# A change to a kernel

A Trainium2 kernel in raw Bass. Each change is traced through the code before it is run; then its result is given, and at the end why.

## The inputs

From the reference program:

~~~python
D_MODEL = 1024
BATCH = 1
SEQ = 1024
DEPTH = 1
DEC_BATCH = 8
DEC_SEQ = 1
PAST_LEN = 1024
PAGE_SIZE = 128
DA_HEADS = 4
DA_QK_DIM = 64
DA_V_DIM = 2 * DA_QK_DIM
FX_HEADS = 8
FX_DIM = 64
DA_Q_COLS = DA_HEADS * 2 * DA_QK_DIM
DA_K_COLS = DA_HEADS * 2 * DA_QK_DIM
DA_V_COLS = DA_HEADS * DA_V_DIM
FX_COLS = FX_HEADS * FX_DIM
D_IN = DA_Q_COLS + DA_K_COLS + DA_V_COLS + 3 * FX_COLS + FX_HEADS
MIX_WIDTH = DA_HEADS * DA_V_DIM + FX_HEADS * FX_DIM
D_FF = 2816
CONV_W = 3
ROPE_THETA = 10000.0
Q_BLOCK = 128
NORM_EPS = 1e-6
kernel_name = "hymba_diff_fox_convffn_step"
_drawn_inputs = setup_inputs
def setup_inputs(seed: int = 0) -> dict:
    key = jax.random.key(seed)
    ks = iter(jax.random.split(key, 40))
    f32 = jnp.float32
    nrm = lambda shape, s=1.0: jax.random.normal(next(ks), shape, f32) * s
    n_pages = PAST_LEN // PAGE_SIZE
    n_pool = (DEC_BATCH * n_pages * 5) // 4
    perm = jax.random.permutation(next(ks), n_pool)[:DEC_BATCH * n_pages]
    page_table = perm.reshape(DEC_BATCH, n_pages).astype(jnp.int32)
    return {
        "x_prompt": nrm((BATCH, SEQ, D_MODEL)),
        "x_sample": nrm((DEC_BATCH, DEC_SEQ, D_MODEL)),
        "cache_diff_k": nrm((DEPTH, n_pool, PAGE_SIZE, DA_HEADS, 2 * DA_QK_DIM)),
        "cache_diff_v": nrm((DEPTH, n_pool, PAGE_SIZE, DA_HEADS, DA_V_DIM)),
        "cache_fox_k": nrm((DEPTH, n_pool, PAGE_SIZE, FX_HEADS, FX_DIM)),
        "cache_fox_v": nrm((DEPTH, n_pool, PAGE_SIZE, FX_HEADS, FX_DIM)),
        "cache_fox_logf": jax.nn.log_sigmoid(3.0 + nrm((DEPTH, n_pool, PAGE_SIZE, FX_HEADS))),
        "state_ffn_conv": nrm((DEPTH, DEC_BATCH, CONV_W - 1, D_FF)),
        "page_table": page_table,
        "attn_pre_g": 1.0 + nrm((DEPTH, D_MODEL), 0.02),
        "w_in": nrm((DEPTH, D_MODEL, D_IN), D_MODEL ** -0.5),
        "b_f": 3.0 + nrm((DEPTH, FX_HEADS), 0.1),
        "lam_q1": nrm((DEPTH, DA_QK_DIM), 0.1),
        "lam_k1": nrm((DEPTH, DA_QK_DIM), 0.1),
        "lam_q2": nrm((DEPTH, DA_QK_DIM), 0.1),
        "lam_k2": nrm((DEPTH, DA_QK_DIM), 0.1),
        "subln_g": 1.0 + nrm((DEPTH, DA_V_DIM), 0.02),
        "w_o": nrm((DEPTH, MIX_WIDTH, D_MODEL), MIX_WIDTH ** -0.5),
        "attn_post_g": 1.0 + nrm((DEPTH, D_MODEL), 0.02),
        "ffn_pre_g": 1.0 + nrm((DEPTH, D_MODEL), 0.02),
        "w_gate": nrm((DEPTH, D_MODEL, D_FF), D_MODEL ** -0.5),
        "w_up": nrm((DEPTH, D_MODEL, D_FF), D_MODEL ** -0.5),
        "conv_w": nrm((DEPTH, CONV_W, D_FF), CONV_W ** -0.5),
        "conv_b": nrm((DEPTH, D_FF), 0.02),
        "w_down": nrm((DEPTH, D_FF, D_MODEL), D_FF ** -0.5),
        "ffn_post_g": 1.0 + nrm((DEPTH, D_MODEL), 0.02),
    }
def setup_inputs(seed=0):
    import zlib
    import numpy as np
    out = dict(_drawn_inputs(seed))
    spreads = {}
    factors = {'lam_q2': 8.0,
     'subln_g': 3.59,
     'attn_post_g': 3.51,
     'ffn_pre_g': 2.781,
     'conv_b': 5.025,
     'ffn_post_g': 16.997,
     'cache_fox_logf': 2.99}
    for name, (base, spread) in spreads.items():
        noise = np.random.default_rng([zlib.crc32(name.encode()), seed]).standard_normal(out[name].shape)
        drawn = base * np.exp(spread * noise) if base else spread * noise
        out[name] = __import__('jax').numpy.asarray(drawn.astype(out[name].dtype))
    for name, factor in factors.items():
        out[name] = (out[name] * factor).astype(out[name].dtype)
    return out
~~~

## The kernel

This version passes the check below. Parts that the changes do not touch are left out, as marked.

~~~python
import math
from contextlib import ExitStack
import numpy as np
import concourse.bass as bass
from concourse import mybir
F32 = mybir.dt.float32
F32R = mybir.dt.float32r
BF16 = mybir.dt.bfloat16
I32 = mybir.dt.int32
ALU = mybir.AluOpType
ACT = mybir.ActivationFunctionType
AX = mybir.AxisListType.X
P = 128
D = 1024
KC = D // P
SEQ = 1024
NT = SEQ // P
DB = 8
TOK = SEQ + DB
THIRD = TOK // 3
PAGES = 8
PAST = PAGES * P
NPOOL = DB * PAGES * 5 // 4
MAPS = 8
HD = 64
GRP = MAPS * HD
FF = 2816
FC = FF // P
EPS = 1e-6
LAM_INIT = 0.8 - 0.6 * math.exp(0.0)
SCALE = HD ** -0.5
NEG = -1e37
THETA = 10000.0
LO_ROW = 32
QA, KA, QF, KF, VA, VF = range(6)
BLOCK_COL = {QA: 0, KA: 512, VA: 1024, QF: 1536, KF: 2048, VF: 2560}
ORDER = [QA, QF, KA, KF, VA, VF]
F_COL = 3072
C_ID, C_MASK, C_SUFFIX, C_ONES, C_HM, C_SELB, C_SIGN, C_ROPE, C_SELH = (
    0, 128, 256, 384, 512, 1024, 1032, 1040, 1040 + 9 * P)
C_END = C_SELH + MAPS * P
# ... lines 42 to 61 left out
        at = C_ROPE + t * P
# ... lines 63 to 70 left out
    def __init__(self, nc, base):
        self.nc, self.base, self.n, self.made = nc, base, 0, {}
    def at(self, off, name, cols, dt=F32):
        assert off + (2 if dt == BF16 else 4) * cols <= 212800, (name, off + 4 * cols)
        key = (off, name, cols, dt)
        if key not in self.made:
            self.made[key] = self._make(off, name, cols, dt)
        return self.made[key]
    def _make(self, off, name, cols, dt):
        self.n += 1
        return self.nc.alloc_sbuf_tensor_at(f"{name}_{self.n}", [P, cols], dt, offset=self.base + off)
def view(tensor, **dims):
    names = list(dims)
    return tensor[:, :].rearrange("p (%s) -> p %s" % (" ".join(names), " ".join(names)),
                             **{n: dims[n] for n in names[:-1]})
HT_BYTES = 4 * KC * TOK
R_HI, R_LO = 0, HT_BYTES
R_ID = 2 * HT_BYTES + 512
R_SMALL = R_ID + 512
R_F = R_SMALL + 256
R_PT = R_F + 864
R_OS = R_SMALL + 1408
R_FREE = R_OS + 4 * D
R_LF = R_OS + 1024
R_OT = 4 * (12 * SEQ + 4 * SEQ)
R_WO = R_FREE + 4 * NT * D
R_ZS = R_FREE + 4 * (4 * KC * GRP + 6 * GRP + 6 * GRP + (NT + 1) * P + KC * P)
R_SCORES = R_ZS + 4 * (6 * GRP + 8 * GRP)
R_ROPE = R_ZS - 4 * (KC * P + (NT + 1) * P)
R_TMP = R_ROPE - 8 * GRP
def project(nc, io, place):
# ... lines 102 to 107 left out
    w_lo = view(place.at(o, "w_lo", 2 * KC * GRP, F32R), s=2, k=KC, n=GRP); o += 8 * KC * GRP
    RAW = 3
    raw = view(place.at(o, "w_raw", RAW * 2 * GRP), s=RAW, k=2, n=GRP); o += 4 * RAW * 2 * GRP
    zst = view(place.at(o, "z_stage", 2 * GRP), s=2, n=GRP); o += 8 * GRP
    zraw = view(place.at(o, "z_raw", 2 * GRP), s=2, n=GRP); o += 8 * GRP
    tmp = view(place.at(o, "rope_tmp", 2 * GRP), s=2, n=GRP); o += 8 * GRP
    rope = view(place.at(o, "rope", (NT + 1) * P), t=NT + 1, n=P); o += 4 * (NT + 1) * P
    hsp = view(place.at(o, "h_sample", KC * P, F32R), k=KC, m=P); o += 4 * KC * P
    assert o == R_ZS
    zs = view(place.at(o, "z_sample", 6 * GRP), g=6, n=GRP); o += 4 * 6 * GRP
    KP = 4
    kpage = view(place.at(o, "k_page", KP * 2 * GRP), s=KP, n=2 * GRP)
    XS = 2
    x_sb = view(place.at(o, "x", XS * D), s=XS, n=D)
    xn = view(place.at(o + 8 * D, "xn", 2 * D), s=2, n=D)
    g_bc = place.at(o + 24 * D, "g_bc", D); o += 4 * KP * 2 * GRP
    assert o == R_SCORES
    scores = place.at(o, "scores", DB * PAGES * 16); o += 4 * DB * PAGES * 16
    qbc = view(place.at(o, "q_bc", 2 * 2 * GRP), s=2, n=2 * GRP); o += 16 * GRP
    small = place.at(R_SMALL, "small", 64)
    ssq, ms, rstd, expo, b_f = (small[:, 9 * n:9 * n + 9] for n in range(5))
    b_f = b_f[:, 0:MAPS]
    f_sb = place.at(R_F, "f_tmp", 3 * (NT + 1) * MAPS)
    junk = scores
    ptab = io["pt_sb"]
    w_v = io["w_in"].rearrange("(k p) n -> p k n", p=P)
    sem = lambda n: io["ctx"].enter_context(nc.semaphore("a_" + n))
    consts_in, ssq_done, ms_done, rstd_done = map(sem, ["consts_in", "ssq_done", "ms_done", "rstd_done"])
    x_in = [sem(f"x_in{s}") for s in range(XS)]
    xn_done, tr_done, hi_done, lo_done = map(sem, ["xn_done", "tr_done", "hi_done", "lo_done"])
    raw_in = [sem(f"raw_in{s}") for s in range(RAW)]
    w_hi_done, w_lo_done, proj_done, evac, rope_step = map(sem, ["w_hi_done", "w_lo_done", "proj_done", "evac", "rope_step"])
    z_done, z_copy = map(sem, ["z_done", "z_copy"])
    stored = [sem("stored0"), sem("stored1")]
    zs_stored, qs_stored = map(sem, ["zs_stored", "qs_stored"])
    qbc_in = [sem("qbc_in0"), sem("qbc_in1")]
    kp_in = [sem(f"kp_in{s}") for s in range(KP)]
    mult_done, red_done, zeroed = map(sem, ["mult_done", "red_done", "zeroed"])
    lf_in = sem("lf_in")
    io["loads_through"] = [(s, 32 * (DB * PAGES // KP)) for s in kp_in] + [(s, 16 * (24 // RAW)) for s in raw_in]
    lf = view(place.at(R_LF, "lf_pages", DB * PAGES * MAPS), g=DB * PAGES, h=MAPS)
    f_prod, ft_done = map(sem, ["f_prod", "ft_done"])
    f_in, wf_done, f_done, f_step, f_stored = map(sem, ["f_in", "wf_done", "f_done", "f_step", "f_stored"])
    PS = io["PS"]
    wf_hi = w_hi[:, 1, 0, 0:KC * MAPS].rearrange("p (k n) -> p k n", n=MAPS)
    wf_lo = w_lo[:, 1, 0, 0:KC * MAPS].rearrange("p (k n) -> p k n", n=MAPS)
    ft = qbc[0:MAPS, :, :].rearrange("p s n -> p (s n)")[:, 0:TOK]
    wf_raw = tmp[:, 0, 0:KC * MAPS].rearrange("p (k n) -> p k n", n=MAPS)
    NS = NT + 1
    steps = [(i, t) for i in range(6) for t in range(NS)]
    is_rope = lambda i, t: ORDER[i] in (QA, KA)
    uses_zraw = lambda i, t: is_rope(i, t) or t == NT
    zr_count = [0]
# ... lines 161 to 165 left out
    pages_at = {}
    per = -(-DB * PAGES // ((6 - PG0) * NS))
    for n in range(DB * PAGES):
        pages_at.setdefault((PG0 + n // per // NS, n // per % NS), []).append(n)
    with nc.Block() as block:
        @block.sync
        def _(sp):
            def load_x(t):
                if t >= XS:
                    sp.wait_ge(xn_done, t - XS + 1)
                n = P if t < NT else DB
                src = io["x"][t * P:t * P + P, :] if t < NT else io["xs"]
                sp.dma_start(x_sb[0:n, t % XS, :], src).then_inc(x_in[t % XS], 16)
            load_x(0)
            sp.dma_start(g_bc[:, :], io["attn_pre_g"].to_broadcast([P, D])).then_inc(consts_in, 16)
            sp.dma_start(ident[:, :], io["consts"][:, C_ID:C_ID + P]).then_inc(consts_in, 16)
            load_x(1)
            sp.dma_start(wf_raw, w_v[:, :, F_COL:F_COL + MAPS]).then_inc(f_in, 16)
            sp.dma_start(b_f, io["b_f"].to_broadcast([P, MAPS])).then_inc(f_in, 16)
            sp.dma_start(ptab[0:1, :], io["page_table"]).then_inc(consts_in, 16)
            sp.dma_start(rope[:, :, :], io["consts"][:, C_ROPE:C_SELH].rearrange("p (t n) -> p t n", n=P)).then_inc(consts_in, 16)
            def load_w(q):
                i, pair = divmod(q, 4)
                if q >= RAW:
                    sp.wait_ge(w_lo_done, q - RAW + 1)
                c = BLOCK_COL[ORDER[i]]
                sp.dma_start(raw[:, q % RAW, :, :], w_v[:, 2 * pair:2 * pair + 2, c:c + GRP]).then_inc(raw_in[q % RAW], 16)
            for t in range(XS, NS):
                load_x(t)
                if t < XS + RAW:
                    load_w(t - XS)
            for q in range(RAW, 16):
                load_w(q)
            sp.wait_ge(z_done, zr_count[PG0 * NS])
            for n, g in enumerate((QA, QF)):
                sp.dma_start(io["qs_dram"][:, n * GRP:n * GRP + GRP], zs[0:DB, g, :]).then_inc(qs_stored, 16)
            sp.wait_ge(qs_stored, 32)
            def load_page(g):
                b, n = divmod(g, PAGES)
                if n == 0:
                    if b >= 2:
                        sp.wait_ge(mult_done, (b - 1) * PAGES)
                    sp.dma_start(qbc[:, b % 2, :], io["qs_dram"][b:b + 1, :].to_broadcast([P, 2 * GRP])).then_inc(qbc_in[b % 2], 16)
                if g >= KP:
                    sp.wait_ge(red_done, g - KP + 1)
                page = sp.value_load(ptab[0:1, g:g + 1], min_val=0, max_val=NPOOL - 1)
                for kind, cache in enumerate((io["c_dk"], io["c_fk"])):
                    sp.dma_start(kpage[:, g % KP, kind * GRP:(kind + 1) * GRP],
                                 cache[bass.ds(page * P, P), :]).then_inc(kp_in[g % KP], 16)
            sp.wait_ge(consts_in, 64)
            q = 16
            for i, t in steps[PG0 * NS:]:
                while q < 24 and ((q - RAW) // 4 - 1, (q - RAW) % 4) < (i, t):
                    load_w(q)
                    q += 1
                for g in pages_at.get((i, t), []):
# ... lines 222 to 226 left out
            load_value_page = value_pages(io, place)[-1]
            for g in range(VP_EARLY):
                load_value_page(sp, g)
            sp.wait_ge(lf_in, 16 * DB * PAGES)
# ... lines 231 to 233 left out
        def _(pool):
# ... lines 235 to 238 left out
            for t in range(NS):
                n = P if t < NT else DB
                pool.wait_ge(ssq_done, t + 1)
                pool.tensor_scalar(ms[0:n, t:t + 1], ssq[0:n, t:t + 1], 1.0 / D, EPS, ALU.mult, ALU.add).then_inc(ms_done, 1)
                pool.wait_ge(ms_done, t + 1)
                pool.tensor_tensor(rstd[0:n, t:t + 1], ms[0:n, t:t + 1], expo[0:n, t:t + 1], ALU.pow).then_inc(rstd_done, 1)
            pool.wait_ge(consts_in, 64)
            with pool.Fori(0, DB * PAGES) as g:
# ... lines 247 to 249 left out
                b = g // PAGES
                if g % PAGES == 0:
                    pool.wait_ge(qbc_in[b % 2], 16 * (b // 2 + 1))
                pool.wait_ge(kp_in[g % KP], 32 * (g // KP + 1))
                pool.tensor_tensor(kpage[:, g % KP, :], kpage[:, g % KP, :], qbc[:, b % 2, :], ALU.mult).then_inc(mult_done, 1)
        @block.scalar
        def _(act):
            def square(t):
                n = P if t < NT else DB
                act.wait_ge(x_in[t % XS], 16 * (t // XS + 1))
                if t:
                    act.wait_ge(ssq_done, t)
                act.activation(junk[0:n, :], x_sb[0:n, t % XS, :], ACT.Square, accum_out=ssq[0:n, t:t + 1]).then_inc(ssq_done, 1)
            def hi_part(t):
                n = P if t < NT else DB
                for half in range(2):
                    act.wait_ge(tr_done, 2 * t + half + 1)
                    src = PS[:, 4 + 2 * (t % 2) + half, 0:4 * n].rearrange("p (k n) -> p k n", n=n)
                    dst = (ht_hi[:, 4 * half:4 * half + 4, t * P:t * P + n] if t < NT else
                           hsp[:, 4 * half:4 * half + 4, 0:n])
                    if t == NT:
                        act.wait_ge(zeroed, 2)
                        act.activation(ht_hi[:, 4 * half:4 * half + 4, SEQ:], src, ACT.Copy).then_inc(hi_done, 1)
                    act.activation(dst, src, ACT.Copy).then_inc(hi_done, 1)
            def w_split(q):
                i, pair = divmod(q, 4)
                act.wait_ge(raw_in[q % RAW], 16 * (q // RAW + 1))
                if i >= 2:
                    act.wait_ge(proj_done, NS * (i - 1))
                if i == 1:
                    act.wait_ge(f_prod, 1)
                act.activation(w_hi[:, i % 2, 2 * pair:2 * pair + 2, :], raw[:, q % RAW, :, :], ACT.Copy).then_inc(w_hi_done, 1)
            square(0)
            square(1)
            act.wait_ge(f_in, 32)
            act.activation(wf_hi, wf_raw, ACT.Copy).then_inc(wf_done, 1)
            for t in range(2, NS):
                square(t)
                hi_part(t - 2)
                if 4 <= t < 4 + RAW:
                    w_split(t - 4)
            hi_part(NT - 1)
# ... lines 292 to 295 left out
            pending = None
            for j, (i, t) in enumerate(steps):
                blk = ORDER[i]
                act.wait_ge(proj_done, j + 1)
# ... lines 300 to 314 left out
                    def pending(i=i, t=t, j=j, slot=slot, blk=blk):
                        if is_rope(i, t):
                            act.wait_ge(z_done, zr_count[j + 1])
                        else:
                            act.wait_ge(evac, j + 1)
                        dst = (io["q_dram"][t * P:(t + 1) * P, (blk == QF) * GRP:(blk == QF) * GRP + GRP]
                               if blk in (QA, QF) else out_of[blk][t * P:(t + 1) * P, :])
                        act.dma_start(dst, zst[:, slot, :]).then_inc(stored[slot], 16)
                elif blk in outs_of:
                    def pending(i=i, blk=blk):
                        act.wait_ge(z_done, zr_count[(i + 1) * NS])
                        act.dma_start(outs_of[blk], zs[0:DB, blk, :]).then_inc(zs_stored, 16)
# ... lines 327 to 342 left out
        def _(dve):
# ... lines 344 to 350 left out
                    if t < NT:
                        hi, dst = ht_hi_f[:, sl, t * P:t * P + n], ht_lo[:, sl, t * P:t * P + n]
                    else:
                        hi, dst = hsp[:, sl, 0:n].bitcast(F32), hsp[:, sl, LO_ROW:LO_ROW + n]
                    if t == NT:
                        dve.tensor_tensor(ht_lo[:, sl, SEQ:], src, ht_hi_f[:, sl, SEQ:], ALU.subtract)
                    dve.tensor_tensor(dst, src, hi, ALU.subtract).then_inc(lo_done, 1)
            def norm(t):
                n = P if t < NT else DB
                dve.wait_ge(rstd_done, t + 1)
                if t >= 2:
                    dve.wait_ge(tr_done, 2 * t - 2)
                dve.scalar_tensor_tensor(xn[0:n, t % 2, :], x_sb[0:n, t % XS, :], rstd[0:n, t:t + 1], g_bc[0:n, :],
                                         ALU.mult, ALU.mult).then_inc(xn_done, 1)
            norm(0)
            norm(1)
            for t in range(2, NS):
                norm(t)
                lo_part(t - 2)
            lo_part(NT - 1)
            lo_part(NT)
            dve.wait_ge(wf_done, 1)
            dve.tensor_tensor(wf_lo, wf_raw, wf_hi.bitcast(F32), ALU.subtract).then_inc(wf_done, 1)
            def w_split(q):
                i, pair = divmod(q, 4)
                dve.wait_ge(w_hi_done, q + 1)
                sl = (slice(None), i % 2, slice(2 * pair, 2 * pair + 2), slice(None))
                dve.tensor_tensor(w_lo[sl], raw[:, q % RAW, :, :], w_hi[sl].bitcast(F32), ALU.subtract).then_inc(w_lo_done, 1)
            for q in range(4):
                w_split(q)
            rs = 0
            fs = 0
            for j, (i, t) in enumerate(steps):
                blk = ORDER[i]
                n = P if t < NT else DB
# ... lines 386 to 441 left out
        def _(pe):
            pe.wait_ge(consts_in, 64)
            for t in range(NS):
                n = P if t < NT else DB
                pe.wait_ge(xn_done, t + 1)
                for half in range(2):
                    if t >= 2:
                        pe.wait_ge(lo_done, 2 * (t - 2) + half + 1)
                    for k in range(4):
                        c = (4 * half + k) * P
                        ins = pe.transpose(PS[:, 4 + 2 * (t % 2) + half, k * n:k * n + n], xn[0:n, t % 2, c:c + P], ident[0:n, 0:n])
                    ins.then_inc(tr_done, 1)
            pe.wait_ge(lo_done, 2 * NS)
            pe.wait_ge(wf_done, 2)
            for i in range(3):
                for k in range(KC):
                    for n, (w, a) in enumerate(((wf_hi, ht_hi), (wf_lo, ht_hi), (wf_hi, ht_lo))):
                        ins = pe.matmul(PS[0:MAPS, 4 + i, 0:THIRD], w[:, k, :], a[:, k, i * THIRD:(i + 1) * THIRD],
                                        start=(k == 0 and n == 0), stop=(k == KC - 1 and n == 2))
            ins.then_inc(f_prod, 1)
            for j, (i, t) in enumerate(steps):
                if t == 0:
                    pe.wait_ge(w_lo_done, 4 * (i + 1))
# ... lines 465 to 469 left out
                for k in range(KC):
                    for n, (a, w) in enumerate(parts):
                        at = a[:, k, t * P:(t + 1) * P] if t < NT else a[:, k, :]
                        ins = pe.matmul(PS[:, j % 4, :], at, w[:, i % 2, k, :], start=(n == 0 and k == 0),
                                        stop=(n == len(parts) - 1 and k == KC - 1))
                ins.then_inc(proj_done, 1)
                if j == 1:
                    pe.wait_ge(ft_done, 1)
                    for u in range(NS):
                        n = P if u < NT else DB
                        ins = pe.transpose(PS[0:n, 7, u * MAPS:(u + 1) * MAPS], ft[:, u * P:u * P + n], ident[0:MAPS, 0:MAPS])
                    ins.then_inc(f_done, 1)
VP_PLACES = ([R_FREE + 8 * GRP * s for s in range(4)]
             + [R_FREE + 4 * (4 * KC * GRP) + 8 * GRP * s for s in range(3)]
             + [8 * GRP * s for s in range(4)] + [R_WO + 4 * (4 + s) * D for s in range(4)])
VP, VP_EARLY = len(VP_PLACES), 7
def value_pages(io, place):
    slots = [place.at(at, f"v_page{s}", 2 * GRP) for s, at in enumerate(VP_PLACES)]
    if "vp_in" not in io:
        io["vp_in"] = [(io["ctx"].enter_context(io["nc"].semaphore(f"d_vp_in{s}")), 0) for s in range(VP_EARLY + 1)] + io["loads_through"]
    vp_in = io["vp_in"]
    def slot(g):
        return slots[g % VP][:, :]
    def load(sp, g):
        page = sp.value_load(io["pt_sb"][0:1, g:g + 1], min_val=0, max_val=NPOOL - 1)
        for kind, cache in enumerate((io["c_dv"], io["c_fv"])):
            sp.dma_start(slot(g)[:, kind * GRP:(kind + 1) * GRP], cache[bass.ds(page * P, P), :]).then_inc(vp_in[g % VP][0], 16)
    return slot, vp_in, load
def decode_constants(io, place):
    consts = place.at(R_ROPE, "consts", C_ROPE - C_SUFFIX)
    lamv = view(place.at(R_TMP, "lam_vectors", 6 * HD), v=6, n=HD)
    if "d_consts_in" not in io:
        io["d_consts_in"] = io["ctx"].enter_context(io["nc"].semaphore("d_consts_in"))
    def load(sp):
        sp.dma_start(consts[:, :], io["consts"][:, C_SUFFIX:C_ROPE]).then_inc(io["d_consts_in"], 16)
        for n, name in enumerate(("lam_q1", "lam_k1", "lam_q2", "lam_k2")):
            sp.dma_start(lamv[:, n, :], io[name].to_broadcast([P, HD])).then_inc(io["d_consts_in"], 16)
    return consts, lamv, io["d_consts_in"], load
def attention_inputs(io, place):
# ... lines 509 to 516 left out
    if "b_load_in" not in io:
        io["b_load_in"] = [io["ctx"].enter_context(io["nc"].semaphore(f"b_{n}")) for n in ("load_in0", "load_in1", "consts_in")]
    *load_in, consts_in = io["b_load_in"]
    def load_constants(sp):
        sp.dma_start(craw, io["consts"][:, C_ID:C_ID + 2 * P]).then_inc(consts_in, 16)
        sp.dma_start(selraw, io["consts"][:, C_SELH:C_SELH + MAPS * P]).then_inc(consts_in, 16)
    def load_unit(sp, u, parts=(0, 1, 2)):
        q, c, kc = io["q_dram"], u * P, u % 4 * P
        k, v = (io["o_dk"], io["o_dv"]) if u < 4 else (io["o_fk"], io["o_fv"])
        k_q_v = ((qk[:, u % 2, 0, :, :], k, kc), (qk[:, u % 2, 1, :, :], q, c), (vr[:, u % 2, :, :], v, kc))
        for dst, src, at in [k_q_v[n] for n in parts]:
            sp.dma_start(dst, src[:, at:at + P].rearrange("(t p) c -> p t c", p=P)).then_inc(load_in[u % 2], 16)
    return qk, vr, probs, asum, craw, selraw, load_in, consts_in, load_constants, load_unit
def decode(nc, io, place):
# ... lines 531 to 537 left out
    small = place.at(R_SMALL, "small", 64)
    vpage, vp_in, load_value_page = value_pages(io, place)
    o = 4 * 4 * 2 * GRP
    epad = view(place.at(o, "e_pad", 2 * DB * PAGES * HD), k=2, g=DB * PAGES, c=HD); o += 8 * DB * PAGES * HD
# ... lines 542 to 557 left out
    PS = io["PS"]
    DOUT, FB, MT, MC, NM, LC, OD, OF = (PS[:, n, :] for n in (0, 1, 2, 3, 4, 5, 6, 7))
    mx, mxc, l_r, coef, lam = (cols[:, n:n + 1] for n in range(5))
    lsum = cols[:, 6:8]
    sem = lambda n: io["ctx"].enter_context(nc.semaphore("d_" + n))
# ... lines 563 to 567 left out
    with nc.Block() as block:
        @block.sync
        def _(sp):
            for g in range(VP_EARLY, DB * PAGES):
                if g >= VP:
                    sp.wait_ge(v_used, g - VP + 1)
                load_value_page(sp, g)
            load_constants, load_unit = attention_inputs(io, place)[-2:]
            load_constants(sp)
            for u in range(2):
                load_unit(sp, u, (0, 1))
            sp.wait_ge(v_used, DB * PAGES)
            for u in range(2):
                load_unit(sp, u, (2,))
        @block.gpsimd
        def _(pool):
            pool.memset(epad[:, :, :, :], 0.0).then_inc(zeroed, 1)
        @block.scalar
        def _(act):
            act.wait_ge(lam_step, 3)
            act.activation(lsum, lsum, ACT.Exp).then_inc(lam_step, 1)
            act.wait_ge(v_step, io["D_SUB"])
            act.activation(scores[:, :], scores[:, :], ACT.Exp).then_inc(e_done, 1)
            act.wait_ge(v_step, io["D_PN"])
            act.activation(npad[0:DB, :], npad[0:DB, :], ACT.Exp).then_inc(e_done, 1)
            act.wait_ge(zeroed, 1)
            act.wait_ge(e_done, 2)
            for b in range(DB):
                act.activation(epad[:, 1, b * PAGES:(b + 1) * PAGES, b * MAPS:(b + 1) * MAPS], sc5[:, 1, b, :, :], ACT.Copy).then_inc(padded, 1)
# ... lines 597 to 599 left out
            def step(ins):
                ins.then_inc(v_step, 1)
                count[0] += 1
                dve.wait_ge(v_step, count[0])
# ... lines 604 to 664 left out
        def _(pe):
# ... lines 666 to 683 left out
            pe.wait_ge(padded, 2 * DB)
            for k, g in enumerate((VA, VF)):
                pe.matmul(DOUT[k * HD:(k + 1) * HD, :], npad[0:DB, k * HD:(k + 1) * HD], zs[0:DB, g, :], start=True, stop=False,
                          skip_group_check=True)
            for g in range(DB * PAGES):
                loaded, before = vp_in[g % VP]
                pe.wait_ge(loaded, before + 32 * (g // VP + 1))
                for k in range(2):
                    ins = pe.matmul(DOUT[k * HD:(k + 1) * HD, :], epad[:, k, g, :], vpage(g)[:, k * GRP:(k + 1) * GRP],
# ... lines 693 to 698 left out
def output_weights(place):
    parts = (("wo_raw", R_WO, F32), ("wo_hi", R_WO + 4 * KC * D, F32R), ("wo_lo", R_WO, F32R))
    return [view(place.at(at, name, KC * D, dt), k=KC, n=D) for name, at, dt in parts]
def attend(nc, io, place):
# ... lines 703 to 729 left out
    PS = io["PS"]
    sem = lambda n: io["ctx"].enter_context(nc.semaphore("b_" + n))
# ... lines 732 to 735 left out
    NPREP = 4
    qk_done, max_step, max_done, exp_done, a_step, a_ready, pv_done, o_done = map(
        sem, ["qk_done", "max_step", "max_done", "exp_done", "a_step", "a_ready", "pv_done", "o_done"])
    UNITS = 8
    jobs = [(u, 2 * g + t, maps) for u in range(UNITS) for g in range(NT // 2)
            for maps in ([(0, 1)] if u < 4 else [(0,), (1,)]) for t in range(2)]
    NJ = len(jobs)
    first_job = [8 * u if u < 4 else 32 + 16 * (u - 4) for u in range(UNITS + 1)]
    maps_before = [0]
    for _, _, maps in jobs:
        maps_before.append(maps_before[-1] + len(maps))
    probs_slot = lambda J, k: 2 * (J % 2) + k if jobs[J][0] < 4 else J % 4
    blocks_of = lambda t: [(c, min(4, t + 1 - c)) for c in range(0, t + 1, 4)]
    def prep_at(J):
        u = jobs[J][0]
        n = J - first_job[u]
        every = (first_job[u + 1] - first_job[u]) // NPREP
        return None if u + 1 == UNITS or n % every else n // every
    t_end, p_end, nb = [0] * NJ, [NPREP] + [0] * (UNITS - 1), NPREP
    for J in range(NJ + 2):
# ... lines 756 to 758 left out
        if J >= 2:
            nb += len(blocks_of(jobs[J - 2][1]))
            t_end[J - 2] = nb
    s_bank, s_free = [], []
    at, last_in = 0, [0] * 4
    for J, (_, t, maps) in enumerate(jobs):
        for _ in maps:
            w = t // 4 + 1
            s_bank.append(at)
            s_free.append(max(last_in[at:at + w]))
            last_in[at:at + w] = [len(s_bank)] * w
            at = (at + w) % 4
    def s_psum(M, n):
        return PS[:, s_bank[M]:s_bank[M] + -(-n // 512), :].rearrange("p b c -> p (b c)")[:, 0:n]
    with nc.Block() as block:
        @block.sync
        def _(sp):
            for u in range(2, UNITS):
                sp.wait_ge(t_done, p_end[u - 2])
                sp.wait_ge(v_ready, u - 1)
                load_unit(sp, u)
            for s in (1, 0):
                if s == 0:
                    sp.wait_ge(t_done, p_end[UNITS - 1])
                sp.dma_start(wo_raw[:, 4 * s:4 * s + 4, :], io["w_o"].rearrange("(k p) n -> p k n", p=P)[:, 4 * s:4 * s + 4, :]).then_inc(wo_in, 16)
            sp.wait_ge(wo_in, 32)
# ... lines 785 to 803 left out
        def _(act):
# ... lines 805 to 825 left out
            def v_hi(u):
                act.wait_ge(load_in[u % 2], 16 * 3 * (u // 2 + 1))
                if u >= 2:
                    act.wait_ge(pv_done, first_job[u - 1] // 2)
                act.activation(vh[:, u % 2, :, :], vr[:, u % 2, :, :], ACT.Copy).then_inc(v_hi_done, 1)
            def evac(G):
                w = P if jobs[2 * G][0] < 4 else HD
                act.wait_ge(pv_done, G + 1)
                if G:
                    act.wait_ge(ot_done, G)
                act.activation(ot[0:w, :, :].rearrange("p q n -> p (q n)"), PS[0:w, 7, 0:2 * P], ACT.Copy).then_inc(pv_copy, 1)
# ... lines 837 to 839 left out
            for J in range(NJ + 3):
# ... lines 841 to 851 left out
                if J < NJ:
                    u, t, maps = jobs[J]
                    for m in maps:
                        M = maps_before[J] + (m if u < 4 else 0)
# ... lines 856 to 864 left out
                        act.activation(probs[:, probs_slot(J, k), 0:n], s_psum(M, n),
                                       ACT.Exp, bias=stat[:, J % 8, k:k + 1], scale=SCALE,
                                       accum_out=stat[:, J % 8, 2 + k:3 + k]).then_inc(exp_done, 1)
                    if J - first_job[u] == 4 and u + 1 < UNITS:
                        v_hi(u + 1)
# ... lines 870 to 872 left out
        def _(dve):
            b = 0
            steps = [0, 0, 0]
            def step(n, s, ins):
                ins.then_inc(s, 1)
                steps[n] += 1
                dve.wait_ge(s, steps[n])
# ... lines 880 to 886 left out
            def prep_lo(n, u):
                nonlocal b
                kind, half = divmod(n, 2)
                dve.wait_ge(t_hi, b + 1)
                cols = slice(half * 512, (half + 1) * 512)
                for m in range(2):
                    src = PS[m * HD:(m + 1) * HD, 4 + b % 3, :]
                    dst, high = ((ks[HD:, u % 2, m, cols], ks[0:HD, u % 2, m, cols]), (ql[0:HD, u % 2, m, cols], qh[0:HD, u % 2, m, cols]))[kind]
                    ins = dve.tensor_tensor(dst, src, high.bitcast(F32), ALU.subtract)
                ins.then_inc(t_lo, 1)
                b += 1
            for n in range(NPREP):
                prep_lo(n, 0)
            def rows_out(G):
                u, t, maps = jobs[2 * G]
                w = P if u < 4 else HD
                c = u * P + (0 if u < 4 else maps[0] * HD)
                dve.wait_ge(ot_done, G + 1)
                for half in range(2):
                    dve.tensor_scalar(o_all[:, t + half, c:c + w], PS[:, 7, (2 + half) * P:(2 + half) * P + w],
                                      stat[:, (2 * G + half) % 8, 4:5], None, ALU.mult).then_inc(o_done, 1)
            for J in range(NJ + 4):
# ... lines 909 to 919 left out
                if J < NJ:
                    u, t, maps = jobs[J]
                    n = (t + 1) * P
                    for m in maps:
                        M = maps_before[J] + (m if u < 4 else 0)
# ... lines 925 to 947 left out
        def _(pe):
# ... lines 949 to 953 left out
            def bank():
                if b >= 3:
                    pe.wait_ge(t_lo, b - 2)
                return PS[:, 4 + b % 3, :]
            def prep(n, u):
                nonlocal b
                kind, half = divmod(n, 2)
                if n == 0:
                    pe.wait_ge(load_in[u % 2], 16 * 3 * (u // 2 + 1))
                dst = bank()
                for c in range(4):
                    ins = pe.transpose(dst[:, c * P:(c + 1) * P], qk_rows[:, u % 2, kind, 4 * half + c, :], ident[:, :])
                ins.then_inc(t_done, 1)
                b += 1
            def qk(J):
# ... lines 969 to 972 left out
                for m in maps:
                    M = maps_before[J] + (m if u < 4 else 0)
# ... lines 975 to 1005 left out
            def pv(G):
# ... lines 1007 to 1015 left out
                for k in range(t + 2):
                    for n, (v, x) in enumerate(((vh, ath), (vh, atl), (vl, ath))):
                        ins = pe.matmul(PS[0:w, 7, 0:2 * P], v[:, u % 2, k, c:c + w], x[:, G % 2, k, :],
                                        start=(k == 0 and n == 0), stop=(k == t + 1 and n == 2))
                ins.then_inc(pv_done, 1)
            def turn_back(G):
                w = P if jobs[2 * G][0] < 4 else HD
                pe.wait_ge(pv_copy, G + 1)
                for half in range(2):
                    ins = pe.transpose(PS[:, 7, (2 + half) * P:(2 + half) * P + w], ot[0:w, half, :], ident[0:w, 0:w])
                ins.then_inc(ot_done, 1)
# ... lines 1027 to 1040 left out
WR = 3
GATE_BANKS, UP_BANKS = (2, 3, 4), (0, 1, 5)
def ffn_product(pe, PS, bank, w_hi, w_lo, ht_hi, ht_lo, slot, i):
    for k in range(KC):
        for n, (w, a) in enumerate(((w_hi, ht_hi), (w_hi, ht_lo), (w_lo, ht_hi))):
            ins = pe.matmul(PS[:, bank, 0:THIRD], w[:, slot, k, :], a[:, k, i * THIRD:(i + 1) * THIRD],
                            start=(k == 0 and n == 0), stop=(k == KC - 1 and n == 2))
    return ins
def ffn_weights(io, place):
# ... lines 1050 to 1054 left out
    if "gu" not in io:
        io["gu"] = [io["ctx"].enter_context(io["nc"].semaphore("e_" + n)) for n in ("raw_in0", "raw_in1", "gu_hi", "gu_lo")]
    *raw_in, gu_hi, gu_lo = io["gu"]
    def load(sp, q):
        w = io[("w_gate", "w_up")[q % 2]].rearrange("(k p) n -> p k n", p=P)
        sp.dma_start(raw[:, q % 2, :, :], w[:, :, q // 2 * P:(q // 2 + 1) * P]).then_inc(raw_in[q % 2], 16)
    def split_hi(act, q):
        act.wait_ge(raw_in[q % 2], 16 * (q // 2 + 1))
        act.activation(w_hi[:, q % WR, :, :], raw[:, q % 2, :, :], ACT.Copy).then_inc(gu_hi, 1)
    def split_lo(pool, q):
        pool.wait_ge(gu_hi, q + 1)
        pool.tensor_tensor(w_lo[:, q % WR, :, :], raw[:, q % 2, :, :], w_hi[:, q % WR, :, :].bitcast(F32), ALU.subtract).then_inc(gu_lo, 1)
    return w_hi, w_lo, gu_lo, load, split_hi, split_lo
def merge(nc, io, place):
# ... lines 1069 to 1078 left out
    h = place.at(o, "h", D); o += 4 * D
    junk = view(place.at(o, "squares", 2 * D), s=2, n=D); o += 8 * D
    g_post = place.at(o, "g_post", D); o += 4 * D
    g_pre = place.at(o, "g_pre", D); o += 4 * D
# ... lines 1083 to 1085 left out
    PS = io["PS"]
    sem = lambda n: io["ctx"].enter_context(nc.semaphore("c_" + n))
    sub_in, consts_in, consts_done, zeroed, w_hi_done, w_lo_done = map(sem, ["sub_in", "consts_in", "consts_done", "zeroed", "w_hi_done", "w_lo_done"])
    x_in = [sem("x_in0"), sem("x_in1")]
    x2_stored = [sem("x2_stored0"), sem("x2_stored1")]
    a_sq, a_rstd, a_norm, pool_step, t_done, t_hi, t_lo, b_done = map(
# ... lines 1092 to 1094 left out
    NS = NT + 1
# ... lines 1096 to 1107 left out
    A, Y, X = 0, 16, 20
    with nc.Block() as block:
        @block.sync
        def _(sp):
# ... lines 1112 to 1114 left out
            for t in range(NS + 1):
# ... lines 1116 to 1119 left out
                if t < NS:
                    if t >= 2:
                        sp.wait_ge(x2_done, t - 1)
                    src = io["x"][t * P:(t + 1) * P, :] if t < NT else io["xs"]
                    sp.dma_start(xr[0:rows(t), t % 2, :], src).then_inc(x_in[t % 2], 16)
                if t >= 1:
                    u = t - 1
# ... lines 1127 to 1131 left out
        def _(pool):
            n_step = 0
            def rstd(t, cs, width, done):
                nonlocal n_step
                n = rows(t)
                pool.tensor_scalar(st[0:n, 1, cs], st[0:n, 0, cs], 1.0 / width, EPS, ALU.mult, ALU.add).then_inc(pool_step, 1)
                n_step += 1
                pool.wait_ge(pool_step, n_step)
                pool.tensor_tensor(st[0:n, 2, cs], st[0:n, 1, cs], st[0:n, 3, cs], ALU.pow).then_inc(done, 1)
            pool.memset(st[:, 3, :], -0.5).then_inc(zeroed, 1)
            pool.wait_ge(zeroed, 1)
            def a_stat(v):
                pool.wait_ge(a_sq, 4 * v + 4)
                rstd(v, slice(A + 4 * (v % 4), A + 4 * (v % 4) + 4), P, a_rstd)
            for v in range(3):
                a_stat(v)
            for u in range(NS):
                pool.wait_ge(y_sq, u + 1)
                rstd(u, slice(Y + u % 2, Y + u % 2 + 1), D, y_rstd)
                if u + 3 < NS:
                    a_stat(u + 3)
                pool.wait_ge(x2_sq, u + 1)
                rstd(u, slice(X + u % 2, X + u % 2 + 1), D, x2_rstd)
                if NT - 2 <= u < NT:
                    split_ffn_lo(pool, u - (NT - 2))
        @block.scalar
        def _(act):
            b = 0
            def hi(t):
                nonlocal b
                n = rows(t)
                for half in range(2):
                    act.wait_ge(t_done, b + 1)
                    src = PS[:, 4 + b % 4, 0:4 * n].rearrange("p (k n) -> p k n", n=n)
                    act.activation(ht_hi[:, 4 * half:4 * half + 4, t * P:t * P + n], src, ACT.Copy).then_inc(t_hi, 1)
                    b += 1
            def a_squares(v):
                n = rows(v)
                for k in range(4):
                    c = A + 4 * (v % 4) + k
                    if v >= 4 and k == 0:
                        act.wait_ge(a_norm, 4 * (v - 3))
                    if v or k:
                        act.wait_ge(a_sq, 4 * v + k)
                    act.activation(junk[0:n, 1, 0:P], attn(v)[:, k * P:(k + 1) * P], ACT.Square, accum_out=st[0:n, 0, c:c + 1]).then_inc(a_sq, 1)
            for v in range(2):
                a_squares(v)
# ... lines 1179 to 1183 left out
            for t in range(NS + 1):
                u = t - 1
                if u >= 0:
# ... lines 1187 to 1190 left out
                    if u >= 2:
                        act.wait_ge(y_scaled, u - 1)
                    act.activation(junk[0:n, 0, :], y_of(u), ACT.Square, accum_out=st[0:n, 0, Y + u % 2:Y + u % 2 + 1]).then_inc(y_sq, 1)
                if t + 1 < NS:
                    hi(t + 1)
                if u >= 0:
# ... lines 1197 to 1200 left out
                    if u >= 2:
                        act.wait_ge(h_done, u - 1)
                    act.activation(junk[0:n, 0, :], x2[0:n, u % 2, :], ACT.Square, accum_out=st[0:n, 0, X + u % 2:X + u % 2 + 1]).then_inc(x2_sq, 1)
                    hi(u)
                    if NT - 2 <= u < NT:
                        split_ffn_hi(act, u - (NT - 2))
        @block.vector
        def _(dve):
            b = 0
            def lo(t):
                nonlocal b
                n = rows(t)
                for half in range(2):
                    dve.wait_ge(t_hi, b + 1)
                    src = PS[:, 4 + b % 4, 0:4 * n].rearrange("p (k n) -> p k n", n=n)
                    sl = (slice(None), slice(4 * half, 4 * half + 4), slice(t * P, t * P + n))
                    dve.tensor_tensor(ht_lo[sl], src, ht_hi[sl].bitcast(F32), ALU.subtract).then_inc(t_lo, 1)
                    b += 1
            def norm_attn(v):
                n = rows(v)
                dve.wait_ge(a_rstd, v + 1)
                for k in range(4):
                    c = A + 4 * (v % 4) + k
                    head = attn(v)[:, k * P:(k + 1) * P]
                    dve.scalar_tensor_tensor(head, head, st[0:n, 2, c:c + 1], g_sub[0:n, :], ALU.mult, ALU.mult).then_inc(a_norm, 1)
# ... lines 1226 to 1236 left out
            for t in range(NS + 1):
# ... lines 1238 to 1242 left out
                if u >= 0:
# ... lines 1244 to 1250 left out
                    dve.wait_ge(y_scaled, u + 1)
                    dve.wait_ge(x_in[u % 2], 16 * (u // 2 + 1))
                    dve.tensor_tensor(row, row, xr[0:m, u % 2, :], ALU.add).then_inc(x2_done, 1)
                    dve.wait_ge(x2_done, u + 1)
# ... lines 1255 to 1260 left out
        def _(pe):
            b = 0
            def turn(t, src):
                nonlocal b
                n = rows(t)
                for half in range(2):
                    if b >= 4:
                        pe.wait_ge(t_lo, b - 3)
                    for k in range(4):
                        c = (4 * half + k) * P
                        ins = pe.transpose(PS[:, 4 + b % 4, k * n:k * n + n], src[:, c:c + P], ident[0:n, 0:n])
                    ins.then_inc(t_done, 1)
                    b += 1
            for t in range(-1, NS + 1):
# ... lines 1275 to 1277 left out
                if 0 <= t < NS:
# ... lines 1279 to 1281 left out
                    for half in range(2):
                        for k in range(KC):
                            if t == 0 and half == 0:
                                pe.wait_ge(w_lo_done, k + 1)
                            for n, (a, w) in enumerate(((ht_hi, w_hi), (ht_hi, w_lo), (ht_lo, w_hi))):
                                ins = pe.matmul(PS[0:rows(t), 2 * (t % 2) + half, :], a[:, k, t * P:t * P + rows(t)],
                                                w[:, k, half * 512:half * 512 + 512],
# ... lines 1289 to 1299 left out
def ffn(nc, io, place):
# ... lines 1301 to 1312 left out
    GW = TOK + 8
    gb = view(place.at(o, "gate", 2 * GW), s=2, t=GW); o += 8 * GW
    cbuf = view(place.at(o, "conv", 2 * TOK), s=2, t=TOK); o += 8 * TOK
    NR = 2 * DB + 4
# ... lines 1317 to 1325 left out
    OS = 4
# ... lines 1327 to 1331 left out
    PS = io["PS"]
    sem = lambda n: io["ctx"].enter_context(nc.semaphore("e_" + n))
# ... lines 1334 to 1337 left out
    def wd_parts(g):
        return (wd_hi, wd_lo) if g < NG - 1 else (wd_last_hi, wd_last_lo)
# ... lines 1340 to 1346 left out
    NG = FC // 2
    NS = NT + 1
    PER = 3 * KC
# ... lines 1350 to 1352 left out
    EARLY = sum(third_of(t) < 2 for t in range(NS))
    FIRST = sum(third_of(t) < 1 for t in range(NS))
    def out_ready(engine, t):
        if t < EARLY:
            engine.wait_ge(out_early, t + 1)
        else:
            engine.wait_ge(out_late, t - EARLY + 1)
    def down_halves(f):
        return [] if f < 2 else [2 * (f - 2), 2 * (f - 2) + 1]
    with nc.Block() as block:
# ... lines 1363 to 1368 left out
            def load_unit(q):
                sp.wait_ge(gu_lo, q - 1)
                load_weights(sp, q)
            def load_down(q):
                if q >= 2:
                    sp.wait_ge(wdl, q - 1)
                sp.dma_start(wd_raw[:, q % 2, :], io["w_down"][q // 2 * P:(q // 2 + 1) * P, q % 2 * 512:q % 2 * 512 + 512]).then_inc(wd_in[q % 2], 16)
# ... lines 1376 to 1431 left out
        def _(act):
            def hi_unit(q):
                if q >= WR:
                    r = q - WR
                    act.wait_ge((gate_done, up_done)[r % 2], r // 2 + 1)
                split_hi(act, q)
# ... lines 1438 to 1475 left out
            for t in range(NS):
                n = rows(t)
                act.wait_ge(t_done, t + 1)
                if t:
                    act.wait_ge(y_sq, t)
                act.activation(sq[0:n, :], y_of(t), ACT.Square, accum_out=stat[0:n, 0, t:t + 1]).then_inc(y_sq, 1)
        @block.vector
        def _(dve):
            def norm(t):
                n = rows(t)
                dve.wait_ge(y_rstd, t + 1)
                if t >= OS:
                    dve.wait_ge(stored[t % OS], 16 * (t // OS))
                dve.scalar_tensor_tensor(out[0:n, t % OS, :], y_of(t), stat[0:n, 2, t:t + 1], g_post[0:n, :], ALU.mult, ALU.mult).then_inc(n_done, 1)
                if t >= EARLY:
                    dve.wait_ge(n_done, t + 1)
                    dve.wait_ge(x2_in[t % OS], 16 * (t // OS + 1))
                    dve.tensor_tensor(out[0:n, t % OS, :], out[0:n, t % OS, :], xr[0:n, t % OS, :], ALU.add).then_inc(out_late, 1)
# ... lines 1494 to 1535 left out
            def unit(q):
                f, up = divmod(q, 2)
                s = q % WR
                pe.wait_ge(gu_lo, q + 1)
                for i in range(3):
                    if f:
                        pe.wait_ge((g_evac, mul_done)[up], 3 * (f - 1) + i + 1)
                    if q == 0 and i < 2:
                        continue
                    ins = ffn_product(pe, PS, (GATE_BANKS, UP_BANKS)[up][i], w_hi, w_lo, ht_hi, ht_lo, s, i)
                ins.then_inc((gate_done, up_done)[up], 1)
# ... lines 1547 to 1602 left out
_SHAPES = {
# ... lines 1604 to 1611 left out
_OUTS = [("y", (1, SEQ, D)), ("ys", (DB, 1, D)), ("o_dk", (1, 1, SEQ, 4, P)), ("o_dv", (1, 1, SEQ, 4, P)),
# ... lines 1613 to 1616 left out
_FLAT = {"y": (SEQ, D), "ys": (DB, D), "o_dk": (SEQ, GRP), "o_dv": (SEQ, GRP), "o_fk": (SEQ, GRP),
         "o_fv": (SEQ, GRP), "o_flf": (SEQ, MAPS), "o_conv": (2, FF), "o_sdk": (DB, GRP), "o_sdv": (DB, GRP),
         "o_sfk": (DB, GRP), "o_sfv": (DB, GRP), "o_sflf": (DB, MAPS), "o_sconv": (DB, 2, FF)}
_ALIAS = {"x": "x_prompt", "xs": "x_sample", "c_dk": "cache_diff_k", "c_dv": "cache_diff_v",
          "c_fk": "cache_fox_k", "c_fv": "cache_fox_v", "c_lf": "cache_fox_logf"}
def build(nc, io):
    with ExitStack() as ctx:
        io["ctx"], io["nc"] = ctx, nc
        place = Place(nc, 16544)
        io["PS"] = ctx.enter_context(nc.psum_tensor("PS", [P, 8, 512], F32))
        io["pt_sb"] = nc.alloc_sbuf_tensor_at("pt_sb", [1, DB * PAGES], I32, offset=place.base + R_PT)
        io["q_dram"] = nc.dram_tensor("q_dram", (SEQ, 2 * GRP), F32).ap()
        io["qs_dram"] = nc.dram_tensor("qs_dram", (DB, 2 * GRP), F32).ap()
        io["x2_dram"] = nc.dram_tensor("x2_dram", (TOK, D), F32).ap()
        io.update(D_PADS=6, D_M1=12, D_DIAG=15, D_SUB=18, D_PN=20, D_L=24, D_GATED=28)
        for phase in PHASES:
            phase(nc, io, place)
PHASES = [project, decode, attend, merge, ffn]
def kernel(**inputs):
# ... lines 1636 to 1638 left out
    arrays, io = {}, {}
    for name, shape in _SHAPES.items():
        a = np.ascontiguousarray(inputs[name]).reshape(shape)
        arrays[f"in_{name}"] = a
        io[name] = nc.dram_tensor(f"in_{name}", a.shape, mybir.dt.from_np(a.dtype), kind="ExternalInput").ap()
    consts = shape_constants()
    arrays["in_consts"] = consts
    io["consts"] = nc.dram_tensor("in_consts", consts.shape, F32, kind="ExternalInput").ap()
    for short, name in _ALIAS.items():
        io[short] = io[name]
    for name, _ in _OUTS:
        io[name] = nc.dram_tensor(f"out_{name}", _FLAT[name], F32, kind="ExternalOutput").ap()
# ... lines 1651 to 1654 left out
~~~

## The check

Each version is built for the chip and then run in the instruction-level simulator with its race detector on. The run must end, and the outputs must be finite and agree with the reference within bounds. A version can fail by a data race, a semaphore race, a deadlock, NaN or inf, wrong values, a read of memory that it has not written, or a refusal by the build. The simulator fills memory that was never written with NaN and refuses most reads of bytes that still belong to an earlier tile. The race detector takes semaphore waits and drains, with what follows from them, as order. Queue order serves between TensorE's matmuls and transposes, except in the row-tile case below; on another engine it does not order a compute instruction's write after an earlier compute instruction's read, whatever the distance. It also counts as data races, when nothing orders them, two engines on one PSUM bank and 32-partition quadrant, reads included; two matmuls from different row tiles of one tiling mode into one bank and quadrant; and two Pool instructions in which different Q7 cores both read or both write the same 16 partitions, the cores being counted from each operand's start partition. A wait on an engine's compute instruction covers its earlier compute instructions. Most reads of SBUF or PSUM bytes last written under another tensor's name are refused, padding included.

## Change 1, to the kernel above

~~~diff
--- before.py
+++ after.py
@@ -117,8 +117,8 @@
     zs = view(place.at(o, "z_sample", 6 * GRP), g=6, n=GRP); o += 4 * 6 * GRP
     KP = 4
     kpage = view(place.at(o, "k_page", KP * 2 * GRP), s=KP, n=2 * GRP)
-    XS = 2
-    x_sb = view(place.at(o, "x", XS * D), s=XS, n=D)
+    x_sb = [place.at(at, f"x{n}", D) for n, at in enumerate((o, o + 4 * D, R_TMP - 16 * GRP, R_TMP - 8 * GRP))]
+    XS = len(x_sb)
     xn = view(place.at(o + 8 * D, "xn", 2 * D), s=2, n=D)
     g_bc = place.at(o + 24 * D, "g_bc", D); o += 4 * KP * 2 * GRP
     assert o == R_SCORES
@@ -145,6 +145,7 @@
     mult_done, red_done, zeroed = map(sem, ["mult_done", "red_done", "zeroed"])
     lf_in = sem("lf_in")
     io["loads_through"] = [(s, 32 * (DB * PAGES // KP)) for s in kp_in] + [(s, 16 * (24 // RAW)) for s in raw_in]
+    io["loads_through"] = [(x_in[n], 16 * len(range(n, NT + 1, XS))) for n in range(XS)] + io["loads_through"]
     lf = view(place.at(R_LF, "lf_pages", DB * PAGES * MAPS), g=DB * PAGES, h=MAPS)
     f_prod, ft_done = map(sem, ["f_prod", "ft_done"])
     f_in, wf_done, f_done, f_step, f_stored = map(sem, ["f_in", "wf_done", "f_done", "f_step", "f_stored"])
@@ -175,11 +176,13 @@
                     sp.wait_ge(xn_done, t - XS + 1)
                 n = P if t < NT else DB
                 src = io["x"][t * P:t * P + P, :] if t < NT else io["xs"]
-                sp.dma_start(x_sb[0:n, t % XS, :], src).then_inc(x_in[t % XS], 16)
+                sp.dma_start(x_sb[t % XS][0:n, :], src).then_inc(x_in[t % XS], 16)
             load_x(0)
             sp.dma_start(g_bc[:, :], io["attn_pre_g"].to_broadcast([P, D])).then_inc(consts_in, 16)
             sp.dma_start(ident[:, :], io["consts"][:, C_ID:C_ID + P]).then_inc(consts_in, 16)
             load_x(1)
+            load_x(2)
+            load_x(3)
             sp.dma_start(wf_raw, w_v[:, :, F_COL:F_COL + MAPS]).then_inc(f_in, 16)
             sp.dma_start(b_f, io["b_f"].to_broadcast([P, MAPS])).then_inc(f_in, 16)
             sp.dma_start(ptab[0:1, :], io["page_table"]).then_inc(consts_in, 16)
@@ -192,8 +195,8 @@
                 sp.dma_start(raw[:, q % RAW, :, :], w_v[:, 2 * pair:2 * pair + 2, c:c + GRP]).then_inc(raw_in[q % RAW], 16)
             for t in range(XS, NS):
                 load_x(t)
-                if t < XS + RAW:
-                    load_w(t - XS)
+                if t >= NS - RAW:
+                    load_w(t - (NS - RAW))
             for q in range(RAW, 16):
                 load_w(q)
             sp.wait_ge(z_done, zr_count[PG0 * NS])
@@ -259,7 +262,7 @@
                 act.wait_ge(x_in[t % XS], 16 * (t // XS + 1))
                 if t:
                     act.wait_ge(ssq_done, t)
-                act.activation(junk[0:n, :], x_sb[0:n, t % XS, :], ACT.Square, accum_out=ssq[0:n, t:t + 1]).then_inc(ssq_done, 1)
+                act.activation(junk[0:n, :], x_sb[t % XS][0:n, :], ACT.Square, accum_out=ssq[0:n, t:t + 1]).then_inc(ssq_done, 1)
             def hi_part(t):
                 n = P if t < NT else DB
                 for half in range(2):
@@ -360,7 +363,7 @@
                 dve.wait_ge(rstd_done, t + 1)
                 if t >= 2:
                     dve.wait_ge(tr_done, 2 * t - 2)
-                dve.scalar_tensor_tensor(xn[0:n, t % 2, :], x_sb[0:n, t % XS, :], rstd[0:n, t:t + 1], g_bc[0:n, :],
+                dve.scalar_tensor_tensor(xn[0:n, t % 2, :], x_sb[t % XS][0:n, :], rstd[0:n, t:t + 1], g_bc[0:n, :],
                                          ALU.mult, ALU.mult).then_inc(xn_done, 1)
             norm(0)
             norm(1)
@@ -486,7 +489,7 @@
 def value_pages(io, place):
     slots = [place.at(at, f"v_page{s}", 2 * GRP) for s, at in enumerate(VP_PLACES)]
     if "vp_in" not in io:
-        io["vp_in"] = [(io["ctx"].enter_context(io["nc"].semaphore(f"d_vp_in{s}")), 0) for s in range(VP_EARLY + 1)] + io["loads_through"]
+        io["vp_in"] = [(io["ctx"].enter_context(io["nc"].semaphore(f"d_vp_in{s}")), 0) for s in range(VP - len(io["loads_through"]))] + io["loads_through"]
     vp_in = io["vp_in"]
     def slot(g):
         return slots[g % VP][:, :]
~~~

### Trace

1. Hunks in order.
 - `x_sb` becomes a list of four [128, 1024] tensors, at `o`, `o + 4 * D`, `R_TMP - 16 * GRP` and `R_TMP - 8 * GRP`. `XS` becomes 4.
 - `loads_through` gains four leading entries `(x_in[n], 16 * len(range(n, NT + 1, XS)))`.
 - `load_x` indexes the list, and `load_x(2)` and `load_x(3)` are added before the `wf_raw` load.
 - The loop over t = 4..8 issues `load_w(t - 6)` for t = 6, 7, 8.
 - `square` and `norm` index the list.
 - `vp_in` makes `VP - len(io["loads_through"])` new semaphores instead of 8.

2. Addresses. HT_BYTES = 4·8·1032 = 33024. R_ID = 66560, R_SMALL = 67072, R_OS = 68480, R_FREE = 72576. R_ZS = 72576 + 98816 = 171392, R_ROPE = 171392 − 8704 = 162688, R_TMP = 158592. From the `o` chain closed by `assert o == R_ZS`: `w_raw` is 138112..150400, `z_stage` 150400..154496, `z_raw` 154496..158592, `rope_tmp` 158592..162688. `x0` is 183680..187776 and `x1` is 187776..191872, the old bytes, with `xn` starting at 191872. `x2` covers exactly `z_stage` and `x3` exactly `z_raw`. Neither touches `w_raw` or `wf_raw`, which lies in `rope_tmp`. The assertion limit of 212800 is far from both.

3. Can `zst` or `zraw` be written while `x2` or `x3` is still needed? Both hold outputs of the projection, whose results exist only after `proj_done`. The exact writing lines are left out, but the printed step loop begins with `act.wait_ge(proj_done, j + 1)`. PE issues no projection before `pe.wait_ge(lo_done, 2 * NS)`. The 18th `lo_done` comes from `lo_part(NT)`, which DVE runs after `norm(8)`, so every DVE read of x is covered. `norm(8)` waited for `rstd_done` 9, hence `ssq_done` 9, hence all nine squares. A writer on ACT or DVE is therefore ordered after reads on either engine through semaphores, without leaning on its own queue order. The last DMA into `x2` (t = 6) and `x3` (t = 7) was awaited by its square. After that the bytes are written and read under the `z_stage` and `z_raw` names, so no stale-name read follows.

4. Reuse of x slots. t = 0..3 load at once into slots 0..3. t = 4 waits `xn_done` ≥ 1, t = 6 waits ≥ 3, t = 8 waits ≥ 5. Each is `norm(t-4)` completed, and that norm followed `square(t-4)` through `ssq_done` and `rstd_done`. ACT waits `x_in[t % 4]` ≥ 16·(t//4 + 1): t = 3 gives 16 on semaphore 3, t = 4 gives 32 on semaphore 0, t = 8 gives 48 on semaphore 0. One DMA at a time is outstanding per semaphore, since the second issue follows the first wait. The t = 8 load has 8 rows and both readers use `0:n` with n = 8, so old rows go unread.

5. Does moving `load_w` later create a cycle? ACT does `w_split(0)` at its t = 4, after `square(4)` and `hi_part(2)`. SP reaches `load_w(0)` after `load_x(6)`, which needs `xn_done` 3. `norm(2)` needs `square(2)`, already issued earlier on ACT, and `tr_done` 2. That is satisfied.
 `w_split(1)` at ACT t = 5 needs `load_w(1)`, behind `load_x(7)` and `xn_done` 4. `norm(3)` needs `square(3)` and `tr_done` 4, and DVE first passes `lo_part(0)`, fed by `hi_part(0)` at ACT t = 2.
 `w_split(2)` at ACT t = 6 needs `load_w(2)`, behind `load_x(8)` and `xn_done` 5. `norm(4)` needs `square(4)` (done at ACT t = 4), `lo_part(1)` (`hi_part(1)` at ACT t = 3) and `tr_done` 6. PE's t = 2 transposes need `xn_done` 3 and `lo_done` up to 2. All lie before the blocked ACT instruction.

6. The ACT `f_in` wait of 32 comes after `square(1)`. SP issues `wf_raw` and `b_f` after `load_x(3)`, and loads 0..3 carry no wait now that `t >= XS` means t ≥ 4. No block there.
 `load_w(3)` waits `w_lo_done` ≥ 1, from DVE's `w_split(0)`, which comes after `lo_part(NT)`. It stood behind `load_x(8)` before as well, and its ACT partner is not among the moved lines. The surrounding ACT lines 292 to 295 are left out and unaltered. Weight loads 0, 1 and 2 go to three different fresh raw slots, with `raw_in` 16 each.

7. `loads_through` length is 4 + 4 + 3 = 11. VP = 4 + 3 + 4 + 4 = 15, so 4 new semaphores are made, total 15 entries. Indices: 0..3 new, 4..7 `x_in0..3`, 8..11 `kp_in`, 12..14 `raw_in`. The last seven keep their indices. Semaphores held by the context: two more for x, four fewer for value pages, so the total falls by two.

8. Base counts. `range(0, 9, 4)` has 3 entries, giving 48. The others have 2 each, giving 32. Actual increments: t = 0, 4, 8 is 48, then 1, 5 and 2, 6 and 3, 7 are 32 each. PE waits `before + 32 * (g // VP + 1)`: g = 4 waits 80 on `x_in0`, g = 19 waits 112, g = 7 waits 64 on `x_in3`, the last g = 63 (slot 3) waits 160 on a new semaphore. Each page load adds 2·16, so the full counts match. The Trainium skill's "DMA: Bandwidth & Descriptors" warns that two DMAs sharing one semaphore can fill each other's counts. Here the wait asks for the sum of both halves of a page, and the next page of that slot waits `v_used`.

9. Early pages 4, 5 and 6 now increment `x_in0..2` inside `project`. Could such an increment meet ACT's x wait? The early loads stand at the end of the SP program, after `load_w(3)` waited `w_lo_done` and after waits on `qs_stored` and `red_done`. `w_lo_done` comes from DVE after `norm(8)`, which followed ACT's last wait on each `x_in`. So the increments are ordered after all those waits. Across phases, semaphores keep their values, as the nonzero bases for `kp_in` already require.

10. Definition order: `x_in` is built before the new `loads_through` line, and `value_pages` is called later, in the SP body. Operands are plain 2-D fp32 SBUF slices starting at partition 0, legal for the DMA, ACT and DVE. The early value places 4..6 lie at 138112..150400, ending where `x2` begins.

11. No fault was found. The riskiest new access is the placement of `x2` and `x3` over `z_stage` and `z_raw`, closed by `pe.wait_ge(lo_done, 2 * NS)` ahead of any projection. Second is the reuse of `x_in` for value pages, where the counts of 48 and 32 match. What remains uncertain is the left-out evacuation lines. The forecast is that the version should pass.

Verdict before the run: it passes the check (chance of passing: 90 in 100).

### Result

The version passed the check.

## Why change 1 passed

A near version failed with a semaphore race:

~~~text
SemaphoreRace: SP (I-1417) increments semaphore 128:a_kp_in0 from 512 to 528 and is not ordered after Pool (I-1661)'s wait for it >= 512, which can be met by SP (I-1253) (incremented it to 496), SP (I-1254) (incremented it to 512) and also by SP (I-1254) (incremented it to 512) and this update: on hardware the wait may pass after either.
~~~

From that version to this one:

~~~diff
--- before.py
+++ after.py
@@ -146,5 +146,5 @@
     lf_in = sem("lf_in")
     io["loads_through"] = [(s, 32 * (DB * PAGES // KP)) for s in kp_in] + [(s, 16 * (24 // RAW)) for s in raw_in]
-    io["loads_through"] += [(x_in[n], 16 * len(range(n, NT + 1, XS))) for n in range(XS)]
+    io["loads_through"] = [(x_in[n], 16 * len(range(n, NT + 1, XS))) for n in range(XS)] + io["loads_through"]
     lf = view(place.at(R_LF, "lf_pages", DB * PAGES * MAPS), g=DB * PAGES, h=MAPS)
     f_prod, ft_done = map(sem, ["f_prod", "ft_done"])
~~~

The weak spot is which semaphores the early value pages use. `VP_EARLY` is 7, so pages 0 to 6 load inside `project`, and `vp_in` now has only 15 − 11 = 4 new semaphores.

The near version appended the `x_in` entries, which put `kp_in` at indices 4 to 7. Value page 4 then incremented `a_kp_in0` from 512 to 528, as the message says. Pool's wait for 512 belongs to page 60, `32 * (g // KP + 1)`. SP's last `load_page`, page 63, waits only `red_done` ≥ 60, which covers pages 0 to 59. Nothing orders the increment after that wait or after the page 60 increments that the wait counts, and the checker's rule, stated in the message, rejects it.

Prepending puts `x_in0..3` at 4 to 7 and returns `kp_in` to 8 to 11, where the earlier kernel's eight new semaphores had kept it. Its first value page is then 8, loaded in `decode`. Pages 4 to 6 increment `x_in0..2`. ACT's last waits on those are in `square(8)`, `square(5)` and `square(6)`, none later than `square(8)`. `norm(8)` follows `square(8)`, DVE's `w_split` follows `norm(8)`, and SP's `load_w(3)` waits `w_lo_done` before any value page. The bases 48, 32, 32, 32 match the nine x loads.

The trace in hindsight. The forecast was right. Step 9 decided it, by ordering the `x_in` increments after ACT's last waits through `w_lo_done`; step 7 placed `kp_in` at 8 to 11. Step 7 did not draw out that keeping those indices matters because slots 4 to 6 are filled early, which the near run shows, and step 11 ranked the `z_stage` and `z_raw` overlay above it. Step 3 leaned on left-out evacuation lines, and steps 6 and 9 on SP and ACT lines partly left out. The pass settles those doubts for the checker on this kernel; chip behaviour was not run.

To carry over. When semaphores are recycled by position in a list, map each index to its first new increment, and check that the incrementing engine has already waited on something that follows the old stream's last wait or the increments that this wait counted; a matching final count is not enough.
